# A change to a kernel

A Trainium2 kernel in raw Bass. Each change is traced through the code before it is run; then its result is given, and at the end why.

## The inputs

From the reference program:

~~~python
D_MODEL = 2048
BATCH = 1
SEQ = 256
DEPTH = 1
DEC_BATCH = 8
DEC_SEQ = 1
PAST_LEN = 1024
PAGE_SIZE = 128
N_ATTN_HEADS = 16
HEAD_DIM = 64
ATTN_WIDTH = N_ATTN_HEADS * HEAD_DIM
MOBA_BLOCK = 256
MOBA_TOPK = 3
Q_SWEEP = 16
D_INNER = D_MODEL
SSM_HEADDIM = 64
N_SSM_HEADS = D_INNER // SSM_HEADDIM
N_SSM_GROUPS = 8
D_STATE = 128
CONV_WIDTH = 4
CONV_DIM = D_INNER + 2 * N_SSM_GROUPS * D_STATE
SSD_CHUNK = 128
D_FF = -(-8 * D_MODEL // (3 * 256)) * 256
EPS = 1e-6
IN_PROJ_DIM = 3 * ATTN_WIDTH + D_INNER + CONV_DIM + N_SSM_HEADS + 2 * D_MODEL
kernel_name = "moba_mamba2_gated_parallel_decoder_step"
_drawn_inputs = setup_inputs
def setup_inputs(seed: int = 0) -> dict:
    key = jax.random.key(seed)
    ks = jax.random.split(key, 28)
    f32 = jnp.float32
    n_pages = PAST_LEN // PAGE_SIZE
    n_used = DEC_BATCH * n_pages
    n_phys = n_used + (n_used + 3) // 4
    def nrm(k, shape, scale=1.0):
        return scale * jax.random.normal(k, shape, f32)
    def gain(k, n):
        return 1.0 + 0.05 * jax.random.normal(k, (DEPTH, n), f32)
    page_table = jax.random.permutation(ks[6], n_phys)[:n_used].reshape(DEC_BATCH, n_pages).astype(jnp.int32)
    dt0 = jnp.exp(jax.random.uniform(ks[11], (DEPTH, N_SSM_HEADS), f32, math.log(1e-3), math.log(1e-1)))
    dt_bias = dt0 + jnp.log(-jnp.expm1(-dt0))
    a_log = jnp.log(jax.random.uniform(ks[12], (DEPTH, N_SSM_HEADS), f32, 1.0, 16.0))
    return {
        "x_prompt": nrm(ks[0], (BATCH, SEQ, D_MODEL)),
        "x_sample": nrm(ks[1], (DEC_BATCH, DEC_SEQ, D_MODEL)),
        "cache_k": nrm(ks[2], (DEPTH, n_phys, PAGE_SIZE, N_ATTN_HEADS, HEAD_DIM)),
        "cache_v": nrm(ks[3], (DEPTH, n_phys, PAGE_SIZE, N_ATTN_HEADS, HEAD_DIM)),
        "state_conv": nrm(ks[4], (DEPTH, DEC_BATCH, CONV_WIDTH - 1, CONV_DIM)),
        "state_ssm": nrm(ks[5], (DEPTH, DEC_BATCH, N_SSM_HEADS, SSM_HEADDIM, D_STATE), 0.3),
        "page_table": page_table,
        "norm_mix_pre": gain(ks[7], D_MODEL),
        "w_in": nrm(ks[8], (DEPTH, D_MODEL, IN_PROJ_DIM), D_MODEL ** -0.5),
        "conv_w": nrm(ks[9], (DEPTH, CONV_WIDTH, CONV_DIM), CONV_WIDTH ** -0.5),
        "conv_b": nrm(ks[10], (DEPTH, CONV_DIM), 0.01),
        "dt_bias": dt_bias,
        "a_log": a_log,
        "d_skip": 1.0 + 0.05 * jax.random.normal(ks[13], (DEPTH, N_SSM_HEADS), f32),
        "ssm_norm": gain(ks[14], D_INNER),
        "w_attn_out": nrm(ks[15], (DEPTH, ATTN_WIDTH, D_MODEL), ATTN_WIDTH ** -0.5),
        "w_ssm_out": nrm(ks[16], (DEPTH, D_INNER, D_MODEL), D_INNER ** -0.5),
        "w_out": nrm(ks[17], (DEPTH, D_MODEL, D_MODEL), D_MODEL ** -0.5),
        "norm_mix_post": gain(ks[18], D_MODEL),
        "norm_ffn_pre": gain(ks[19], D_MODEL),
        "w_gate": nrm(ks[20], (DEPTH, D_MODEL, D_FF), D_MODEL ** -0.5),
        "w_up": nrm(ks[21], (DEPTH, D_MODEL, D_FF), D_MODEL ** -0.5),
        "w_down": nrm(ks[22], (DEPTH, D_FF, D_MODEL), D_FF ** -0.5),
        "norm_ffn_post": gain(ks[23], D_MODEL),
    }
def setup_inputs(seed=0):
    import zlib
    import numpy as np
    out = dict(_drawn_inputs(seed))
    spreads = {}
    factors = {'conv_b': 3.569}
    for name, (base, spread) in spreads.items():
        noise = np.random.default_rng([zlib.crc32(name.encode()), seed]).standard_normal(out[name].shape)
        drawn = base * np.exp(spread * noise) if base else spread * noise
        out[name] = __import__('jax').numpy.asarray(drawn.astype(out[name].dtype))
    for name, factor in factors.items():
        out[name] = (out[name] * factor).astype(out[name].dtype)
    return out
~~~

## The kernel

This version passes the check below. Parts that the changes do not touch are left out, as marked.

~~~python
import concourse.bass as bass
from concourse import mybir
from contextlib import ExitStack
fp32 = mybir.dt.float32
f32r = mybir.dt.float32r
i32 = mybir.dt.int32
ALU = mybir.AluOpType
ACT = mybir.ActivationFunctionType
AX = mybir.AxisListType
P = 128
D = 2048
KT = D // P
TP = 256
NB = 8
T = TP + NB
# ... lines 16 to 19 left out
SH = 32
NG = 8
NST = 128
XT = 16
# ... lines 24 to 28 left out
NPG = PAST // PG
# ... lines 30 to 35 left out
KG = 8
RING = 4
LOADS = 5
K_PACE = 1.58
NEGF = -float(2 ** 99)
def bass_hybrid_decoder_layer(nc, a, o):
    ctx = ExitStack()
    with ctx:
        def sem(name):
            return ctx.enter_context(nc.semaphore(name))
        base = (nc.sbuf_base + 63) // 64 * 64
        room = [base]
        def keep(name, shape, dt=fp32):
            n = 4
            for s in shape[1:]:
                n *= s
            t = nc.alloc_sbuf_tensor_at(name, shape, dt, offset=room[0])
            room[0] += (n + 63) // 64 * 64
            return t
        raw = keep("raw", [P, LOADS, KG, 256])
        w_lo = nc.alloc_sbuf_tensor_at("w_lo", [P, LOADS, KG, 256], f32r, offset=base)
        w_hi = keep("w_hi", [P, RING, KG, P], f32r)
        ident = keep("ident", [P, P])
        ones = keep("ones", [P, P])
        upper = keep("upper", [P, P])
        cmask = keep("cmask", [P, TP])
        dmask = keep("dmask", [P, 64])
# ... lines 63 to 68 stand in the diff
        dskip = keep("dskip", [P, XT])
        heads_c = keep("heads_c", [SH, 4])
        pages = keep("pages", [1, NB * NPG], i32)
        nsum = keep("nsum", [P, 4, 4])
        nsd = keep("nsd", [P, 4, 4])
        nrs = keep("nrs", [P, 4, 4])
        sq = keep("sq", [P, 2, T])
        tmp = keep("tmp", [P, 2, T])
        att_st = keep("att_st", [P, 2, 8])
# ... lines 78 to 85 left out
        K = 1024
        TB = T * 4
        x_hi = at("x_hi", [P, KT, T], f32r, 0)
        x_lo = at("x_lo", [P, KT, T], f32r, KT * TB)
# ... lines 90 to 143 left out
        xtok = at("xtok", [P, 3, D], fp32, U0)
# ... lines 145 to 149 left out
        dsk = at("dsk", [P, SH], fp32, U0 + 41 * K)
# ... lines 151 to 183 left out
        y1 = at("y1", [P, 2, D], fp32, 0)
        ftok = at("ftok", [P, 2, 3 * 512], fp32, 16 * K)
        f_blocks = at("f_blocks", [P, 4, TP], fp32, 28 * K)
        y1s = at("y1s", [P, P], fp32, E0)
# ... lines 188 to 197 left out
        gemm_ps = [ctx.enter_context(nc.psum_tensor(f"gemm{n}", [P, 512], fp32)) for n in range(4)]
# ... lines 199 to 205 left out
        x1_spill = nc.dram_tensor("x1_spill", [T, D], fp32, kind="Internal").ap()
# ... lines 207 to 292 left out
        UN = [196, 198, 199, 201, 202, 204, 205, 206]
        STATE = [130 + 9 * m // 4 for m in range(4 * NB)]
        FS = [B_FF + 12 + 5 * m for m in range(4 * NB)]
# ... lines 296 to 303 stand in the diff
            "bc_turned bc_out bp_done bd_cp s2_dec s2_sum st_sum st_mul z_tanh u_done qb_in k_mul k_red sm_pe max_dve "
# ... lines 305 to 312 stand in the diff
         xdt_done, m_done, y_done, xw_done, fin_out, bc_turned, bc_out, bp_done, bd_cp, s2_dec, s2_sum, st_sum, st_mul, z_tanh,
         u_done, qb_in, k_mul, k_red, sm_pe, max_dve, p_sub, p_exp, p_sum, p_done, v_mm, vm_done,
         vs_mm, v_cp, smp_cp, own_done, us_done, un_sq, un_add, un_mm, un_sd, un_mul, u_hi, u_lo, a_hi_done, a_lo_done, ao_sum, ao_hi, ao_lo, sq_done, tk_acc, tk_sum,
         tk_tr, ts_dve, ts_pe, ts_act, tk_turned, tk_put, tk_back, tk_sd, m_x1, x1_back, x1_out, x1_in, r2_sd, r2_diag, r2_mm, ff_tanh, ff_prod, ff_hi,
         ff_lo, yo_done, y_out, dve_self, act_self, gp_self) = [sem(n) for n in names]
        free_out = [sem(f"free_out{n}") for n in range(2)]
        gs_out = [sem(f"gs_out{n}") for n in range(2)]
        ct_out = sem("ct_out")
        loaded = [sem(f"loaded{s}") for s in range(LOADS)]
        x_in = [sem(f"x_in{c}") for c in range(3)]
# ... lines 323 to 327 left out
        def rounded(b):
            return w_ff[:, b - EARLY[0]] if b in EARLY else w_hi[:, b % RING]
        def wait(eng, s, v):
            if v > 0:
                eng.wait_ge(s, v)
        def then(eng, ins, s, v):
            ins.then_inc(s, 1)
            eng.wait_ge(s, v)
# ... lines 336 to 370 left out
        def value_slot(m, half, e):
            i = (4 * m + 2 * half + e) % 6
# ... lines 373 to 379 left out
                return side[2][:, 0:P]
            return side[c][:, :] if j == 3 else ftok[:, c, j * 512:(j + 1) * 512]
        p_last_o = at_pair["o", 7]
# ... lines 383 to 388 stand in the diff
        @block.sync
        def _(sp):
            sp.dma_start(xtok[0:NB, 2, :], a["x_sample"][:, 0, :]).then_inc(x_in[2], 16)
            for c in range(2):
                sp.dma_start(xtok[:, c, :], a["x_prompt"][0, c * P:(c + 1) * P, :]).then_inc(x_in[c], 16)
            def row_stores(b):
                if b == ROWS[0] + 3:
                    sp.wait_ge(row_cp, 1)
                    sp.dma_start(q_row.rearrange("b (t d) -> (b t) d", d=P), srow[:, 0, :]).then_inc(q_put, 16)
                for w, (name, t, put) in enumerate((("k", k_blocks, k_out), ("v", v_blocks, v_out))):
                    if b == ROWS[2 + 2 * w] - 1:
                        sp.wait_ge(kv_turned, 2 * w + 2)
# ... lines 401 to 405 left out
                    if b == ROWS[2 + 2 * w] + 4:
                        sp.wait_ge(row_cp, w + 2)
                        dst = o[name + "_sample"][0, :, 0].rearrange("b (t h) d -> (b t) (h d)", h=2)
                        sp.dma_start(dst, srow[:, 1 + w, :]).then_inc(put, 16)
                if b == ROWS[4] + 8:
                    sp.wait_ge(v_out, KV_OUT)
                    for c in range(2):
                        src = o["v_prompt"][0, 0, c * P:(c + 1) * P].rearrange("s h d -> s (h d)")
                        sp.dma_start(vtok[:, c, :], src).then_inc(v_back, 16)
# ... lines 415 to 419 left out
            def conv_state(b):
                if b == 2:
# ... lines 422 to 424 left out
                    for q in range(4):
                        sp.dma_start(state_b[32 * q:32 * q + 3 * NB], by_block[q]).then_inc(state_in, 16)
            def key_loads(b):
                for m in range(NB * NPG):
# ... lines 429 to 431 left out
                    if m == 0:
                        sp.wait_ge(vecs_in, 64)
                        sp.wait_ge(spre_done, 1)
                        sp.wait_ge(q_put, 16)
                    if g == 0:
                        wait(sp, k_mul, NPG * (n - 1) + 1)
                        sp.dma_start(qb[:, n % 2, :], q_row[n, :].partition_broadcast(P)).then_inc(qb_in, 16)
# ... lines 439 to 514 left out
            def decay_rows(b):
# ... lines 516 to 525 left out
                for g in range(NG):
                    if b == SSD[g]:
                        if g == 0:
                            sp.wait_ge(pv_mm, AT)
                            sp.wait_ge(v_out, KV_OUT)
                        wait(sp, y_mm, g)
                        four = ac_row[4 * g:4 * g + 4]
                        sp.dma_start(dec_a[:, :, :], four.partition_broadcast(P)).then_inc(r_in, 16)
                        sp.dma_start(dec_b[:, :, :], four[:, P:TP].partition_broadcast(P)).then_inc(r_in, 16)
            def tail_stores(b):
                if b == CT_AT + 5:
                    sp.wait_ge(ct_turned, 1)
                    for dst, rows in ((o["conv_prompt"][0, 0], slice(0, 3)), (o["conv_sample"][0, :, 2], slice(3, 3 + NB))):
                        by_block = dst.rearrange("w (t q j) -> q t w j", q=4, j=32)
                        for q in range(4):
                            sp.dma_start(by_block[q], tails_b[32 * q:32 * q + 32, rows, :]).then_inc(ct_out, 16)
            def x_again(b):
                if b == B_O + 8:
                    sp.wait_ge(ao_lo, KT)
                    for c in range(2):
                        sp.dma_start(x1tok[:, c, :], a["x_prompt"][0, c * P:(c + 1) * P, :]).then_inc(x1_back, 16)
                    sp.dma_start(x1s, a["x_sample"][:, 0, :].rearrange("b (t p) -> (b t) p", p=P)).then_inc(x1_back, 16)
                if b == B_FF + 10:
                    sp.wait_ge(m_x1, 10)
                    sp.wait_ge(ts_dve, 3)
                    for c in range(2):
                        sp.dma_start(x1_spill[c * P:(c + 1) * P, :], x1tok[:, c, :]).then_inc(x1_out, 16)
                    sp.dma_start(x1_spill[TP:T, :].rearrange("b (t p) -> (b t) p", p=P), x1s).then_inc(x1_out, 16)
                if b == B_DN + 8:
                    sp.wait_ge(x1_out, 48)
                    sp.wait_ge(ff_lo, FT)
                    sp.wait_ge(mm_done, B_DN)
                    for c in range(2):
                        sp.dma_start(y1[:, c, :], x1_spill[c * P:(c + 1) * P, :]).then_inc(x1_in, 16)
                    sp.dma_start(y1s[:, :], x1_spill[TP:T, :].rearrange("b (t p) -> (b t) p", p=P)).then_inc(x1_in, 16)
            def turned_rows(b):
                for n, (b0, step) in enumerate(((B_O, 8), (B_DN, 24))):
                    for j in range(3):
                        d, cols = b - b0 - step * (j + 1), slice(j * 512, (j + 1) * 512)
                        if d == 2:
                            sp.wait_ge(tk_turned, 6 * n + 2 * j + 2)
                            rows = tok_rows[n, j].rearrange("(c i) (t q e) -> q i t c e", i=32, q=4, e=32)
                            src = f_blocks if n else m_blocks[:, 4 * j:4 * j + 4]
                            for q in range(4):
                                sp.dma_start(rows[q], src[32 * q:32 * q + 32].rearrange("i t (c e) -> i t c e", e=32))\
                                    .then_inc(tk_put, 16)
                        if d == 4:
                            sp.wait_ge(tk_put, 64 * (3 * n + j + 1))
                            dst = ftok if n else mtok
                            sp.dma_start(dst[:, 0:2, cols], tok_rows[n, j].rearrange("(c p) d -> p c d", p=P))\
                                .then_inc(tk_back, 16)
# ... lines 577 to 589 left out
            for n in range(LOADS):
                if n == 0:
                    dst, src = weights(0)
                    sp.dma_start(dst[:, :, 0:P], src[:, :, 0:P]).then_inc(raw_first, 16)
                    sp.dma_start(dst[:, :, P:2 * P], src[:, :, P:2 * P]).then_inc(loaded[0], 16)
                    continue
                if n == 1:
                    sp.wait_ge(rows_in, 16 * 6)
                    sp.wait_ge(wrow_in, 16)
                sp.dma_start(*weights(n)).then_inc(loaded[n], 16)
            for b in range(END):
                wait(sp, mm_done, b)
                side_work(b)
            for n, (j, c) in enumerate(y_order):
                if n == len(y_order) - 2:
                    continue
                cols = slice(j * 512, (j + 1) * 512)
                sp.wait_ge(yo_done, n + 1)
                if c < 2:
                    sp.dma_start(o["y_prompt"][0, c * P:(c + 1) * P, cols], y1[:, c, cols]).then_inc(y_out, 16)
                else:
                    sp.dma_start(o["y_sample"][:, 0, :].rearrange("b (t p) -> (b t) p", p=P), y1s[:, :]).then_inc(y_out, 16)
            for s in range(2):
                sp.wait_ge(s2_out[s], 16 * 2 * NB)
# ... lines 614 to 622 stand in the diff
            def made_one(ins):
                made[0] += 1
                then(gp, ins, consts_made, made[0])
            def drained(ins):
                made[1] += 1
                then(gp, ins, gp_self, made[1])
            made_one(gp.memset(ident[:, :], 0.0))
            made_one(gp.affine_select(out=ident[:, :], in_=ident[:, :], compare_op=ALU.not_equal, fill=1.0, base=0,
# ... lines 631 to 641 stand in the diff
            drained(gp.affine_select(out=cmask[:, P:TP], in_=cmask[:, P:TP], compare_op=ALU.is_ge, fill=NEGF, base=0,
                                     pattern=[[-1, P]], channel_multiplier=1))
            drained(gp.memset(dmask[:, :], 0.0))
            drained(gp.affine_select(out=dmask[:, :], in_=dmask[:, :], compare_op=ALU.is_equal, fill=NEG, base=0,
# ... lines 646 to 649 left out
                                         pattern=[[-sign * 32, 4]], channel_multiplier=sign))
            drained(gp.memset(hmask[:, :], 0.0))
            drained(gp.memset(sc_end[:, :], 0.0))
            for off in (0, 32, 72, 104):
# ... lines 654 to 661 stand in the diff
                drained(gp.tensor_copy(dskip[rows, :], dsk[rows, h:SH:2]))
            gp.wait_ge(cst_turned, 1)
            gp.wait_ge(rows_cp, 3)
            olds = state_t[:, :, 0:3 * NB].rearrange("p t (b w) -> p t b w", w=3)
            for w in range(3):
                k = conv_k[:, w, :].unsqueeze(2).to_broadcast([P, CT, NB])
                drained(gp.tensor_tensor(out=sp_w[:, w], in0=olds[:, :, :, w], in1=k, op=ALU.mult))
            drained(gp.tensor_tensor(out=sp_w[:, 0], in0=sp_w[:, 0], in1=sp_w[:, 1], op=ALU.add))
            drained(gp.tensor_tensor(out=sp_w[:, 0], in0=sp_w[:, 0], in1=sp_w[:, 2], op=ALU.add))
            bias = conv_bias[:, :].unsqueeze(2).to_broadcast([P, CT, NB])
            then(gp, gp.tensor_tensor(out=spre[:, :, :], in0=sp_w[:, 0], in1=bias, op=ALU.add), spre_done, 1)
# ... lines 673 to 685 left out
            def ends(b):
                for g in range(NG):
                    d = b - SSD[g]
                    if d == 5:
# ... lines 690 to 697 left out
                        gp.tensor_tensor(out=by_head(xw[:, :]), in0=by_head(xw1[:, 0]), in1=w, op=ALU.mult)\
                            .then_inc(xw_done, 1)
                    if d == 6:
                        gp.wait_ge(xdt_done, 2 * g + 2)
                        w = dend[:, 1, 4 * g:4 * g + 4].unsqueeze(2).to_broadcast([P, 4, HD])
                        gp.tensor_tensor(out=by_head(xw1[:, 1]), in0=by_head(xdt[:, 1]), in1=w, op=ALU.mult)\
# ... lines 704 to 708 left out
        def _(act):
            def func(out, in_, f=ACT.Copy, **kw):
                return nc.scalar.activation(out, in_, f, **kw)
            self_count = [0]
            def drained(ins):
                self_count[0] += 1
                then(act, ins, act_self, self_count[0])
            def first_rounding(b):
                blk = blocks[b]
# ... lines 718 to 723 stand in the diff
                    act.wait_ge(a_lo_done, AT)
                    act.wait_ge(mm_done, B_O)
                if b not in EARLY:
                    wait(act, mm_done, b - RING + 1)
                func(rounded(b)[:, 0:blk.kts], raw[:, s, 0:blk.kts, blk.n * P:(blk.n + 1) * P]).then_inc(hi_done, 1)
            def next_loads(b):
                for n in first_free.get(b, ()):
                    wait(act, mm_done, b - RING + 1)
                    act.dma_start(*weights(n)).then_inc(loaded[n % LOADS], 16)
            def hi_half(b, blk):
# ... lines 734 to 739 left out
                if b == EARLY[0]:
                    first_rounding(EARLY[1])
                    first_rounding(EARLY[2])
# ... lines 743 to 749 stand in the diff
                    .then_inc(h_hi, 1)
            for n, g in enumerate(("norm_mix_pre", "norm_mix_post", "norm_ffn_pre", "norm_ffn_post", "ssm_norm")):
                act.dma_start(cst_v[n * XT:(n + 1) * XT, :], a[g][0].rearrange("(k p) -> k p", p=P)).then_inc(rows_in, 16)
            act.dma_start(cst_v[5 * XT:7 * XT, :], a["conv_b"][0].rearrange("(k p) -> k p", p=P)).then_inc(rows_in, 16)
            act.dma_start(cst_w[:, :], a["conv_w"][0].rearrange("n (k p) -> (n k) p", p=P)).then_inc(wrow_in, 16)
            act.wait_ge(consts_made, 3)
            func(nsd[:, 3, 3:4], eps[:, 0:1], ACT.Sqrt)
            act.wait_ge(x_sum2, 1)
            func(nsd[0:NB, 0, 2:3], nsum[0:NB, 0, 2:3], ACT.Sqrt, bias=eps[0:NB, 0:1], scale=1.0 / D).then_inc(x_sd, 1)
            act.wait_ge(x_in[0], 16)
            drained(func(junk[:, 0, 0:1024], xtok[:, 0, 0:1024], ACT.Square, accum_out=nsum[:, 0, 0:1]))
# ... lines 761 to 783 stand in the diff
                    act.wait_ge(rows_cp, 3)
            def token_rows(b):
                if b in ROWS[0::2]:
# ... lines 787 to 790 left out
                if b == ROWS[0] + 4:
                    act.wait_ge(row_tr, 1)
                    func(srow[:, 0, :], side[0][0:64, 0:P]).then_inc(row_cp, 1)
                for w in (1, 2):
                    if b == ROWS[2 * w] + 4:
                        act.wait_ge(row_tr, w + 1)
                        func(srow[:, w, :], side[2][0:64, 0:P]).then_inc(row_cp, 1)
            def time_steps(b):
                if b == DT + 2:
                    act.wait_ge(vecs_in, 64)
# ... lines 801 to 804 left out
                    func(heads_c[:, 2:3], heads_c[:, 1:2], ACT.Exp).then_inc(dt_act, 1)
# ... lines 806 to 950 left out
            def evac(pr, i, p):
                par = p % 2
                for n in range(pr.halves):
# ... lines 954 to 996 left out
                    elif pr.kind == "up":
                        act.wait_ge(ff_prod, t + 1)
                        func(g_hi[:, t, :], glu[:, 2, n, :]).then_inc(ff_hi, 1)
                if pr.kind == "ao":
                    for n in range(2):
                        t = 2 * i + n
                        act.wait_ge(ao_sum, t + 1)
                        func(m_hi[:, t, :], gate_s[:, t, :], scale=0.5).then_inc(ao_hi, 1)
                if pr.kind == "o" and i == 7:
                    token_root(1, 1)
                    for k in range(KT):
                        h_hi_of(k, 2, 1)
                        if k == 0:
                            act.wait_ge(ts_dve, 4)
                            func(x_hi[:, :, TP:T], hs).then_inc(ts_act, 1)
# ... lines 1012 to 1039 left out
            act.dma_start(o["y_prompt"][0, c * P:(c + 1) * P, j * 512:(j + 1) * 512],
                          y1[:, c, j * 512:(j + 1) * 512]).then_inc(y_out, 16)
        @block.vector
        def _(dve):
            v = nc.vector
            self_count = [0]
            def drained(ins):
                self_count[0] += 1
                then(dve, ins, dve_self, self_count[0])
# ... lines 1049 to 1052 left out
            def mul(out, x, y):
                return v.tensor_tensor(out, x, y, ALU.mult)
            def stt(out, x, scalar, y, op0, op1, **kw):
                return v.scalar_tensor_tensor(out=out, in0=x, scalar=scalar, in1=y, op0=op0, op1=op1, **kw)
# ... lines 1057 to 1062 stand in the diff
            def lo_half(b, blk):
                if b in EARLY[1:] or b == EARLY[-1] + 1:
                    return
                if b != EARLY[0]:
                    second_rounding(b)
                if b == EARLY[0] - 1:
                    second_rounding(EARLY[0])
                if b == EARLY[0]:
                    second_rounding(EARLY[1])
# ... lines 1072 to 1078 stand in the diff
                stt(x_lo[:, k, 0:TP], h_bank[m][k % len(h_bank[m])][:, 0:TP], gains[:, gain, k:k + 1],
                    x_hi[:, k, 0:TP].bitcast(fp32), ALU.mult, ALU.subtract).then_inc(h_lo, 1)
            def token_rs(n):
                drained(v.reciprocal(nrs[:, n, 0:2], nsd[:, n, 0:2]))
            def sample_rs(n, rooted=0):
                wait(dve, ts_act, rooted)
                drained(v.reciprocal(nrs[:, n, 2:3], nsd[:, n, 2:3]))
            dve.wait_ge(x_in[2], 16)
# ... lines 1087 to 1119 stand in the diff
                    dve.wait_ge(dt_act, 4)
                    then(dve, v.tensor_scalar(dt_w[:, 3, :], dt_w[:, 5, :], heads_c[:, 0:1], 0.0, ALU.add, ALU.max),
                         dt_dve, 1)
                    then(dve, v.tensor_tensor(dt_w[:, 4, :], dt_w[:, 3, :], dt_w[:, 2, :], ALU.add), dt_dve, 2)
                    then(dve, v.tensor_scalar(dt_w[:, 5, :], dt_w[:, 4, :], heads_c[:, 2:3], -1.0, ALU.mult, ALU.mult),
# ... lines 1125 to 1128 left out
                if b == DT + 11:
                    dve.wait_ge(dt_pe, 2)
                    then(dve, v.tensor_copy(acum[:, :, :].rearrange("p c h -> p (c h)"), side[3][:, P:P + 2 * SH]),
                         dt_dve, 5)
                    v.tensor_tensor(dend[:, :, :].rearrange("p c h -> p (c h)"), side[3][:, P + 2 * SH:P + 4 * SH],
                                    acum[:, :, :].rearrange("p c h -> p (c h)"), ALU.subtract).then_inc(dt_dve, 1)
            def conv_state(b):
                if b == 12:
                    dve.wait_ge(state_in, 64)
                    v.transpose(state_t[:, :, :], state_b[:, :, :]).then_inc(cst_turned, 1)
            def token_rows(b):
                for m in range(1, 5):
                    if b == ROWS[m]:
                        half = (m - 1) % 2
                        all_freed(dve, "kv"[m // 3], 2 * half + 1)
                        src, dst, ts = (kT, vT)[m // 3], (k_blocks, v_blocks)[m // 3], slice(4 * half, 4 * half + 4)
                        v.transpose(dst[:, ts, :], src[:, ts, 0:TP]).then_inc(kv_turned, 1)
            def own_scores(b):
                if b == ROWS[2] + 6:
                    dve.wait_ge(row_cp, 2)
# ... lines 1149 to 1153 left out
                    drained(v.tensor_copy(own, dmask[:, :].unsqueeze(2).to_broadcast([P, 64, 2])))
                    v.tensor_tensor(own[0:64], own[0:64], own_s[:, :].unsqueeze(1).to_broadcast([64, 64, 2]), ALU.add)\
                        .then_inc(own_put, 1)
            def attention(b):
                for i in range(AT):
                    d = b - ATT - 5 * i
                    if d == 4:
                        dve.wait_ge(k_out, KV_OUT)
# ... lines 1162 to 1442 left out
            def evac(pr, i, p):
# ... lines 1444 to 1475 left out
                if pr.kind in ("o", "dn") and i < 7:
# ... lines 1477 to 1482 left out
                    if i < 6:
# ... lines 1484 to 1489 left out
                        v.transpose(dst, tmp[:, :, 0:TP]).then_inc(tk_turned, 1)
                    if i == 0:
                        wait(dve, tk_sum, done // 7)
                        v.tensor_tensor(acc[:, :], sq[:, 0, :], sq[:, 1, :], ALU.add).then_inc(tk_acc, 1)
                    else:
                        drained(v.tensor_tensor(sq[:, 0, :], sq[:, 0, :], sq[:, 1, :], ALU.add))
                        dve.wait_ge(tk_acc, done)
                        v.tensor_tensor(acc[:, :], acc[:, :], sq[:, 0, :], ALU.add).then_inc(tk_acc, 1)
                if pr.kind in ("o", "dn") and i == 7:
                    dve.wait_ge(sq_done, KT if pr.kind == "o" else 2 * KT)
                    rep = (mtok[:, 2, 2 * P:3 * P] if pr.kind == "o" else same[:, :]).rearrange("p (b t) -> p b t", t=KT)
                    cols = [x[:, TP:T].unsqueeze(2).to_broadcast([P, NB, KT]) for x in (acc[:, :], sq[:, 0, :], sq[:, 1, :])]
                    dve.wait_ge(tk_acc, 7 if pr.kind == "o" else 14)
# ... lines 1503 to 1505 left out
                    sample_columns(i).then_inc(ts_dve, 1)
                if pr.kind == "o" and i == 7:
                    second_norm()
                if pr.kind == "gate":
                    for n in range(2):
                        dve.wait_ge(mm_done, last_of[p][n] + 1)
                        mul(glu[:, 0, n, :], gemm_ps[2 * par + n][:, 0:T], r2b[:, :]).then_inc(free_out[par], 1)
                    for n in range(2):
                        dve.wait_ge(ff_tanh, 2 * i + n + 1)
                        last = marked(stt(glu[:, 1, n, :], glu[:, 1, n, :], 1.0, glu[:, 0, n, :], ALU.add, ALU.mult))
                    dve.wait_ge(dve_self, last)
                if pr.kind == "up":
                    if i == 8:
                        dve.wait_ge(x1_out, 48)
                    for n in range(2):
                        dve.wait_ge(mm_done, last_of[p][n] + 1)
                        then(dve, stt(glu[:, 2, n, :], gemm_ps[2 * par + n][:, 0:T], 0.5, r2b[:, :], ALU.mult, ALU.mult),
                             free_out[par], freed(p) - 1 + n)
                        mul(glu[:, 2, n, :], glu[:, 2, n, :], glu[:, 1, n, :]).then_inc(ff_prod, 1)
                    for n in range(2):
                        t = 2 * i + n
                        dve.wait_ge(ff_hi, t + 1)
                        v.tensor_tensor(g_lo[:, t, :], glu[:, 2, n, :], g_hi[:, t, :].bitcast(fp32), ALU.subtract)\
                            .then_inc(ff_lo, 1)
            def side_work(b):
# ... lines 1531 to 1542 left out
                new_states(b)
                sample_u(b)
                u_norm(b)
                conv_tails(b)
                attn_halves(b)
                ff_norm(b)
            drive(dve, lo_half, evac, side_work)
            dve.wait_ge(x1_in, 48)
            dve.wait_ge(tk_back, 96)
            dve.wait_ge(tk_sd, 2)
            token_rs(3)
            for j, c in y_order:
                cols = slice(j * 512, (j + 1) * 512)
                if c == 2:
                    sample_rs(3, 5)
                elif j == 3:
                    dve.wait_ge(tk_tr, 8)
                y = y1[:, c, cols] if c < 2 else y1s[:, :]
                stt(y, f_part(j, c), nrs[:, 3, c:c + 1], y, ALU.mult, ALU.add).then_inc(yo_done, 1)
        @block.tensor
        def _(pe):
            mm = nc.tensor.matmul
            def turn(out, in_):
                k = in_.shape[0]
                if in_.shape[-1] == P:
                    return nc.tensor.transpose(out, in_, ident[0:k, 0:k])
                return mm(out, in_, ident[0:k, 0:k], start=True, stop=True)
            def products(b, blk):
# ... lines 1571 to 1574 left out
                    if b % 2 == B_FF % 2:
                        fresh_products(b, blk)
                    return
                if b == 1:
# ... lines 1579 to 1585 stand in the diff
                if pr.kind == "ao" and fresh:
                    pe.wait_ge(a_lo_done, AT)
                for k in range(blk.kts):
                    x = blk.kg * KG + k
                    if fresh:
# ... lines 1591 to 1606 stand in the diff
                ins.then_inc(mm_done, 1)
            def fresh_products(b, blk):
                par = blk.p % 2
                if b == B_FF:
                    wait(pe, free_out[par], 2 * (blk.p // 2))
                pe.wait_ge(lo_done, b + 2)
                s = blk.load % LOADS
                for k in range(KG):
                    x = blk.kg * KG + k
                    pe.wait_ge(h_lo, KT + x + 1)
                    if x == 0:
                        pe.wait_ge(ts_dve, 5)
                    if x == 10:
                        pe.wait_ge(ts_act, 4)
                        mm(side[2][:, 130:132], same[:, :], part[:, 8:10], start=True, stop=True).then_inc(ts_pe, 1)
                    for n in range(2):
                        out, cols = gemm_ps[2 * par + n][:, 0:T], slice(n * P, (n + 1) * P)
                        mm(out, rounded(b + n)[:, k], x_hi[:, x], start=(x == 0), stop=False)
                        mm(out, rounded(b + n)[:, k], x_lo[:, x], start=False, stop=False)
                        ins = mm(out, w_lo[:, s, k, cols], x_hi[:, x], start=False, stop=(x == KT - 1))
                        if k == KG - 1:
# ... lines 1628 to 1640 stand in the diff
                pe.wait_ge(m_x1, 2 * (k // 4) + 4 if k else 2)
                for c in range(2):
                    ins = turn(bank[:, c * P:(c + 1) * P], x1tok[:, c, cols])
# ... lines 1644 to 1661 stand in the diff
                if b == ROWS[0]:
                    all_freed(pe, "q", 3)
                    pe.wait_ge(smp_cp, 1)
                    turn(side[0][0:64, 0:P], smp[:, 0, :]).then_inc(row_tr, 1)
                for w in (1, 2):
                    if b == ROWS[2 * w]:
                        pe.wait_ge(row_cp, w)
                        pe.wait_ge(smp_cp, w + 1)
                        turn(side[2][0:64, 0:P], smp[:, w, :]).then_inc(row_tr, 1)
            def time_steps(b):
                if b == DT + 3:
                    pe.wait_ge(dt_dve, 3)
                    for w in range(2):
                        for c in range(2):
                            ins = turn(side[3][:, (2 * w + c) * SH:(2 * w + c + 1) * SH], dt_w[:, 4 + w, c * P:(c + 1) * P])
# ... lines 1677 to 1688 left out
            def attention(b):
                for i in range(AT):
                    d = b - ATT - 5 * i
                    if d == 0:
                        pe.wait_ge(row_cp, 3)
# ... lines 1694 to 1709 left out
                    if d == 10:
                        pe.wait_ge(v_back, 32)
# ... lines 1712 to 1920 left out
~~~

## The check

Each version is built for the chip and then run in the instruction-level simulator with its race detector on. The run must end, and the outputs must be finite and agree with the reference within bounds. A version can fail by a data race, a semaphore race, a deadlock, NaN or inf, wrong values, a read of memory that it has not written, or a refusal by the build. The simulator fills memory that was never written with NaN and refuses most reads of bytes that still belong to an earlier tile.

## Change 1, to the kernel above

~~~diff
--- before.py
+++ after.py
@@ -63,6 +63,7 @@
         hmask = keep("hmask", [P, 8])
         bsel = keep("bsel", [P, 4])
         eps = keep("eps", [P, 1])
+        sdiag = keep("sdiag", [NB, NB])
         gains = keep("gains", [P, 5, KT])
         conv_k = keep("conv_k", [P, 4, CT])
         conv_bias = keep("conv_bias", [P, CT])
@@ -296,8 +297,8 @@
         K_AT = [30 + int(K_PACE * m) for m in range(NB * NPG)]
         V_AT = [x for four in VE for x in four]
         names = (
-            "hi_done lo_done mm_done rows_in vecs_in state_in cs_out consts_made cst_t rows_cp "
-            "x_sum2 x_sd x_rs x_half0 x_half1 xs_pe xs_dve xs_act wrow_in raw_first x_tr h_hi h_lo cst_turned row_tr row_cp kv_turned k_out v_out v_back q_put own_put "
+            "hi_done lo_done mm_done rows_in vecs_in state_in consts_made cst_t rows_cp "
+            "x_sum2 x_sd x_rs x_by_act x_by_dve first_hi first_lo xs_pe xs_dve xs_act wrow_in raw_first x_tr h_hi h_lo cst_turned row_tr row_cp kv_turned k_out v_out v_back q_put own_put "
             "dt_act dt_dve dt_pe spre_done conv_st conv_tanh xbc_done "
             "ct_turned s_mm s_max s_exp s_rcp s_norm pt_mm pt_cp pv_mm attn_cp gs_back rows_put r_in sc_in "
             "tr_mm cb_mm y_mm fin_mm e_done bt_cp fin_cp xdt_done m_done y_done xw_done fin_out "
@@ -305,8 +306,8 @@
             "p_sub p_exp p_sum p_done v_mm vm_done vs_mm v_cp smp_cp own_done us_done un_sq un_add un_mm un_sd un_mul u_hi u_lo "
             "a_hi_done a_lo_done ao_sum ao_hi ao_lo sq_done tk_acc tk_sum tk_tr ts_dve ts_pe ts_act tk_turned tk_put tk_back tk_sd m_x1 x1_back x1_out x1_in r2_sd "
             "r2_diag r2_mm ff_tanh ff_prod ff_hi ff_lo yo_done y_out dve_self act_self gp_self").split()
-        (hi_done, lo_done, mm_done, rows_in, vecs_in, state_in, cs_out, consts_made, cst_t, rows_cp,
-         x_sum2, x_sd, x_rs, x_half0, x_half1, xs_pe, xs_dve, xs_act, wrow_in, raw_first, x_tr, h_hi, h_lo, cst_turned, row_tr, row_cp, kv_turned, k_out, v_out, v_back, q_put,
+        (hi_done, lo_done, mm_done, rows_in, vecs_in, state_in, consts_made, cst_t, rows_cp,
+         x_sum2, x_sd, x_rs, x_by_act, x_by_dve, first_hi, first_lo, xs_pe, xs_dve, xs_act, wrow_in, raw_first, x_tr, h_hi, h_lo, cst_turned, row_tr, row_cp, kv_turned, k_out, v_out, v_back, q_put,
          own_put, dt_act, dt_dve, dt_pe, spre_done, conv_st,
          conv_tanh, xbc_done, ct_turned, s_mm, s_max, s_exp, s_rcp, s_norm, pt_mm, pt_cp, pv_mm, attn_cp,
          gs_back, rows_put, r_in, sc_in, tr_mm, cb_mm, y_mm, fin_mm, e_done, bt_cp, fin_cp,
@@ -383,6 +384,8 @@
         other = 2 * (p_last_o % 2)
         h_bank = [[side[0], side[1], side[2], side[3], gemm_ps[2], gemm_ps[3]],
                   [gemm_ps[other], gemm_ps[other + 1], side[3]]]
+        def x_slot(k):
+            return h_bank[0][k % 6][:, k % 12 // 6 * TP:k % 12 // 6 * TP + TP]
         sq_s = junk3[0:NB, :]
         xs_t = junk[:, 1, 0:KT * NB].rearrange("p (k b) -> p k b", b=NB)
         block = ctx.enter_context(nc.Block())
@@ -614,9 +617,8 @@
             sp.wait_ge(k_out, KV_OUT)
             sp.wait_ge(v_out, KV_OUT)
             sp.wait_ge(fin_out, 16 * NG)
-            sp.wait_ge(ct_out, 16 * 8)
+            sp.wait_ge(ct_out, 16 * 9)
             sp.wait_ge(y_out, 16 * 9)
-            sp.wait_ge(cs_out, 16)
         @block.gpsimd
         def _(gp):
             made = [0, 0]
@@ -631,11 +633,6 @@
                                       pattern=[[-1, P]], channel_multiplier=1))
             made_one(gp.memset(eps[:, :], EPS))
             made_one(gp.memset(ones[:, :], 1.0))
-            for n, g in enumerate(("dt_bias", "a_log")):
-                gp.dma_start(heads_c[:, n:n + 1], a[g][0].rearrange("(h o) -> h o", o=1)).then_inc(vecs_in, 16)
-            gp.dma_start(dsk[:, :], a["d_skip"][0].partition_broadcast(P)).then_inc(vecs_in, 16)
-            gp.dma_start(pages[0:1, :], a["page_table"].rearrange("b g -> (b g)").rearrange("(o n) -> o n", o=1))\
-                .then_inc(vecs_in, 16)
             drained(gp.affine_select(out=upper[:, :], in_=ones[:, :], compare_op=ALU.is_ge, fill=0.0, base=0,
                                      pattern=[[1, P]], channel_multiplier=-1))
             drained(gp.memset(cmask[:, :], 0.0))
@@ -654,8 +651,13 @@
                 drained(gp.affine_select(out=hmask[:, :], in_=hmask[:, :], compare_op=ALU.not_equal, fill=1.0,
                                          base=-off, pattern=[[-1, 8]], channel_multiplier=1))
             gp.wait_ge(loaded[0], 16)
+            for n, g in enumerate(("dt_bias", "a_log")):
+                gp.dma_start(heads_c[:, n:n + 1], a[g][0].rearrange("(h o) -> h o", o=1)).then_inc(vecs_in, 16)
+            gp.dma_start(dsk[:, :], a["d_skip"][0].partition_broadcast(P)).then_inc(vecs_in, 16)
+            gp.dma_start(pages[0:1, :], a["page_table"].rearrange("b g -> (b g)").rearrange("(o n) -> o n", o=1))\
+                .then_inc(vecs_in, 16)
             drained(gp.memset(state_b[:, :, :], 0.0))
-            gp.dma_start(o["conv_sample"][0, :, 0:2, :], a["state_conv"][0, :, 1:3, :]).then_inc(cs_out, 16)
+            gp.dma_start(o["conv_sample"][0, :, 0:2, :], a["state_conv"][0, :, 1:3, :]).then_inc(ct_out, 16)
             gp.wait_ge(vecs_in, 64)
             for h in range(2):
                 rows = slice(h * HD, (h + 1) * HD)
@@ -718,6 +720,9 @@
                 s = blk.load % LOADS
                 if b == 0:
                     act.wait_ge(raw_first, 16)
+                    func(w_hi[:, 0, 0:4], raw[:, 0, 0:4, 0:P]).then_inc(first_hi, 1)
+                    func(w_hi[:, 0, 4:KG], raw[:, 0, 4:KG, 0:P]).then_inc(hi_done, 1)
+                    return
                 elif blk.n == 0 or b == 1:
                     act.wait_ge(loaded[s], 16 * (blk.load // LOADS + 1))
                 if b == EARLY[0]:
@@ -743,7 +748,7 @@
                 next_loads(b)
             def x_first_hi(k):
                 act.wait_ge(x_tr, k + 1)
-                func(x_hi[:, k, 0:TP], h_bank[0][k % 6][:, 0:TP], scale=gains[:, 0, k:k + 1]).then_inc(h_hi, 1)
+                func(x_hi[:, k, 0:TP], x_slot(k), scale=gains[:, 0, k:k + 1]).then_inc(h_hi, 1)
             def h_hi_of(k, gain, m):
                 act.wait_ge(x_tr, KT * m + k + 1)
                 func(x_hi[:, k, 0:TP], h_bank[m][k % len(h_bank[m])][:, 0:TP], scale=gains[:, gain, k:k + 1])\
@@ -761,23 +766,23 @@
             act.wait_ge(x_sum2, 2)
             func(nsd[:, 0, 0:1], nsum[:, 0, 0:1], ACT.Sqrt, bias=nsum[:, 3, 0:1], scale=1.0 / D).then_inc(x_sd, 1)
             act.wait_ge(x_rs, 2)
-            func(xtok[:, 0, 0:1024], xtok[:, 0, 0:1024], scale=nrs[:, 0, 0:1]).then_inc(x_half0, 1)
+            func(xtok[:, 0, 0:1024], xtok[:, 0, 0:1024], scale=nrs[:, 0, 0:1]).then_inc(x_by_act, 1)
             act.wait_ge(x_in[1], 16)
             drained(func(junk[:, 0, 1024:2048], xtok[:, 1, 0:1024], ACT.Square, accum_out=nsum[:, 0, 1:2]))
+            act.wait_ge(cst_t, 1)
+            func(gains[:, :, :], gemm_ps[0][:, 0:5 * XT].rearrange("p (n k) -> p n k", k=XT)).then_inc(rows_cp, 1)
             act.wait_ge(x_sum2, 3)
             func(nsd[:, 0, 1:2], nsum[:, 0, 1:2], ACT.Sqrt, bias=nsum[:, 3, 1:2], scale=1.0 / D).then_inc(x_sd, 1)
-            func(xtok[:, 0, 1024:2048], xtok[:, 0, 1024:2048], scale=nrs[:, 0, 0:1]).then_inc(x_half0, 1)
-            act.wait_ge(cst_t, 1)
-            func(gains[:, :, :], gemm_ps[0][:, 0:5 * XT].rearrange("p (n k) -> p n k", k=XT)).then_inc(rows_cp, 1)
+            act.wait_ge(xs_dve, 2)
+            func(x_hi[:, :, TP:T], xs_t).then_inc(xs_act, 1)
             func(conv_bias[:, :], gemm_ps[0][:, 5 * XT:7 * XT], scale=0.5).then_inc(rows_cp, 1)
             def x_first(b):
-                if b == 0:
-                    act.wait_ge(xs_dve, 2)
-                    func(x_hi[:, :, TP:T], xs_t).then_inc(xs_act, 1)
                 if b < 3:
                     for k in range((0, 8, 14)[b], (8, 14, 16)[b]):
                         x_first_hi(k)
                 if b == 0:
+                    act.wait_ge(x_rs, 3)
+                    func(xtok[:, 1, 1024:2048], xtok[:, 1, 1024:2048], scale=nrs[:, 0, 1:2]).then_inc(x_by_act, 1)
                     act.wait_ge(cst_t, 2)
                     func(conv_k[:, :, :], gemm_ps[1][:, 0:P].rearrange("p (n k) -> p n k", k=CT), scale=0.5)\
                         .then_inc(rows_cp, 1)
@@ -1057,6 +1062,11 @@
             def second_rounding(b):
                 blk = blocks[b]
                 s, cols = blk.load % LOADS, slice(blk.n * P, (blk.n + 1) * P)
+                if b == 0:
+                    dve.wait_ge(first_hi, 1)
+                    v.tensor_tensor(w_lo[:, 0, 0:4, 0:P], raw[:, 0, 0:4, 0:P], w_hi[:, 0, 0:4].bitcast(fp32),
+                                    ALU.subtract).then_inc(first_lo, 1)
+                    return
                 dve.wait_ge(hi_done, b + 1)
                 v.tensor_tensor(w_lo[:, s, 0:blk.kts, cols], raw[:, s, 0:blk.kts, cols],
                                 rounded(b)[:, 0:blk.kts].bitcast(fp32), ALU.subtract).then_inc(lo_done, 1)
@@ -1072,7 +1082,7 @@
                     second_rounding(EARLY[2])
             def x_first_lo(k):
                 dve.wait_ge(h_hi, k + 1)
-                stt(x_lo[:, k, 0:TP], h_bank[0][k % 6][:, 0:TP], gains[:, 0, k:k + 1],
+                stt(x_lo[:, k, 0:TP], x_slot(k), gains[:, 0, k:k + 1],
                     x_hi[:, k, 0:TP].bitcast(fp32), ALU.mult, ALU.subtract).then_inc(h_lo, 1)
             def h_lo_of(k, gain, m):
                 dve.wait_ge(h_hi, KT * m + k + 1)
@@ -1087,33 +1097,40 @@
             stt(sq_s, xtok[0:NB, 2, :], 1.0, xtok[0:NB, 2, :], ALU.mult, ALU.mult,
                 accum_out=nsum[0:NB, 0, 2:3]).then_inc(x_sum2, 1)
             dve.wait_ge(x_sd, 1)
-            v.reciprocal(nrs[0:NB, 0, 2:3], nsd[0:NB, 0, 2:3]).then_inc(x_rs, 1)
+            then(dve, v.reciprocal(nrs[0:NB, 0, 2:3], nsd[0:NB, 0, 2:3]), x_rs, 1)
             dve.wait_ge(consts_made, 3)
+            v.tensor_scalar(sdiag[:, :], ident[0:NB, 0:NB], nrs[0:NB, 0, 2:3], None, ALU.mult).then_inc(xs_dve, 1)
             for c in range(2):
                 dve.wait_ge(x_in[c], 16)
                 half = xtok[:, c, 1024:2048]
                 drained(stt(junk2[:, c, :], half, 1.0, half, ALU.mult, ALU.mult, accum_out=nsum[:, 1, c:c + 1]))
                 v.tensor_scalar(nsum[:, 3, c:c + 1], nsum[:, 1, c:c + 1], 1.0 / D, eps[:, 0:1], ALU.mult, ALU.add)\
                     .then_inc(x_sum2, 1)
+                if c == 1:
+                    dve.wait_ge(rows_cp, 1)
+                    dve.wait_ge(xs_pe, 1)
+                    then(dve, v.tensor_tensor(xs_t, gemm_ps[1][:, P:2 * P].rearrange("p (k b) -> p k b", b=NB),
+                                              gains[:, 0, :].unsqueeze(2).to_broadcast([P, KT, NB]), ALU.mult), xs_dve, 2)
                 dve.wait_ge(x_sd, 2 + c)
                 then(dve, v.reciprocal(nrs[:, 0, c:c + 1], nsd[:, 0, c:c + 1]), x_rs, 2 + c)
                 if c == 0:
-                    v.tensor_scalar(xtok[0:NB, 2, :], xtok[0:NB, 2, :], nrs[0:NB, 0, 2:3], None, ALU.mult)\
-                        .then_inc(xs_dve, 1)
-            for n in range(2):
-                half = xtok[:, 1, n * 1024:(n + 1) * 1024]
-                v.tensor_scalar(half, half, nrs[:, 0, 1:2], None, ALU.mult).then_inc(x_half1, 1)
-            dve.wait_ge(rows_cp, 2)
-            dve.wait_ge(xs_pe, 1)
-            then(dve, v.tensor_tensor(xs_t, gemm_ps[1][:, P:2 * P].rearrange("p (k b) -> p k b", b=NB),
-                                      gains[:, 0, :].unsqueeze(2).to_broadcast([P, KT, NB]), ALU.mult), xs_dve, 2)
+                    half = xtok[:, 0, 1024:2048]
+                    v.tensor_scalar(half, half, nrs[:, 0, 0:1], None, ALU.mult).then_inc(x_by_dve, 1)
+            half = xtok[:, 1, 0:1024]
+            v.tensor_scalar(half, half, nrs[:, 0, 1:2], None, ALU.mult).then_inc(x_by_dve, 1)
+            dve.wait_ge(xs_act, 1)
+            v.tensor_tensor(x_lo[:, :, TP:T], xs_t, x_hi[:, :, TP:T].bitcast(fp32), ALU.subtract).then_inc(xs_dve, 1)
             def x_first(b):
                 if b == 0:
-                    dve.wait_ge(xs_act, 1)
-                    v.tensor_tensor(x_lo[:, :, TP:T], xs_t, x_hi[:, :, TP:T].bitcast(fp32), ALU.subtract)\
-                        .then_inc(xs_dve, 1)
-                if b < 3:
-                    for k in range((0, 8, 14)[b], (8, 14, 16)[b]):
+                    for k in range(4):
+                        x_first_lo(k)
+                    dve.wait_ge(hi_done, 1)
+                    v.tensor_tensor(w_lo[:, 0, 4:KG, 0:P], raw[:, 0, 4:KG, 0:P], w_hi[:, 0, 4:KG].bitcast(fp32),
+                                    ALU.subtract).then_inc(lo_done, 1)
+                    for k in range(4, 8):
+                        x_first_lo(k)
+                elif b < 3:
+                    for k in range((8, 14)[b - 1], (14, 16)[b - 1]):
                         x_first_lo(k)
             def time_steps(b):
                 if b == DT + 4:
@@ -1579,7 +1596,10 @@
                     pe.wait_ge(rows_cp, 3)
                 if b == first_of[blk.p]:
                     wait(pe, free_out[par], 2 * (blk.p // 2))
-                pe.wait_ge(lo_done, b + 1)
+                if b == 0:
+                    pe.wait_ge(first_lo, 1)
+                else:
+                    pe.wait_ge(lo_done, b + 1)
                 s, cols = blk.load % LOADS, slice(blk.n * P, (blk.n + 1) * P)
                 out = gemm_ps[2 * par + blk.n][:, 0:T]
                 fresh = pr.idx == 0 and blk.n == 0
@@ -1591,16 +1611,21 @@
                         if pr.kind == "q":
                             pe.wait_ge(h_lo, x + 1)
                             if x == 4:
+                                pe.wait_ge(lo_done, 1)
                                 pe.wait_ge(wrow_in, 16)
                                 turn(gemm_ps[1][:, 0:P], cst_w[:, :]).then_inc(cst_t, 1)
-                            if x + 6 < KT:
-                                x_turn(x + 6)
+                            if x < 2:
+                                x_turn(x + 6, 1)
                         if pr.kind == "so":
                             pe.wait_ge(u_lo, x + 1)
                         if pr.kind == "o":
                             pe.wait_ge(ao_lo, x + 1)
                         if pr.kind == "dn":
                             pe.wait_ge(ff_lo, x + 1)
+                    if b == 1:
+                        if k >= 3:
+                            x_turn(8 + k, 0)
+                        x_turn(8 + k, 1)
                     mm(out, rounded(b)[:, k], pr.hi[:, x], start=(x == 0), stop=False)
                     mm(out, rounded(b)[:, k], pr.lo[:, x], start=False, stop=False)
                     ins = mm(out, w_lo[:, s, k, cols], pr.hi[:, x], start=False, stop=(x == pr.kt - 1))
@@ -1628,13 +1653,14 @@
                             ins.then_inc(mm_done, 1)
                     if x + 3 < KT:
                         x1_turn(x + 3)
-            def x_turn(k):
-                bank, cols = h_bank[0][k % 6], slice(k * P, (k + 1) * P)
-                wait(pe, h_lo, k - 5)
-                pe.wait_ge(x_half0, k // 8 + 1)
-                turn(bank[:, 0:P], xtok[:, 0, cols])
-                pe.wait_ge(x_half1, k // 8 + 1)
-                turn(bank[:, P:2 * P], xtok[:, 1, cols]).then_inc(x_tr, 1)
+            def x_turn(k, c):
+                if c == 1 or k > 10:
+                    wait(pe, h_lo, k - 5)
+                by, half = ((x_by_act, 1), (x_by_dve, 2))[c] if k < 8 else ((x_by_dve, 1), (x_by_act, 2))[c]
+                pe.wait_ge(by, half)
+                ins = turn(x_slot(k)[:, c * P:(c + 1) * P], xtok[:, c, k * P:(k + 1) * P])
+                if c == 1:
+                    ins.then_inc(x_tr, 1)
             def x1_turn(k):
                 bank, cols = h_bank[1][k % 3], slice(k * P, (k + 1) * P)
                 wait(pe, h_lo, KT + k - 2 if k >= 3 else 0)
@@ -1644,18 +1670,22 @@
                 ins.then_inc(x_tr, 1)
             def warm(count):
                 for _ in range(count):
-                    mm(gemm_ps[3][:, 0:P], ident[:, :], ident[:, :], start=True, stop=True)
+                    mm(gemm_ps[3][:, 2 * P:3 * P], ident[:, :], ident[:, :], start=True, stop=True)
             pe.wait_ge(consts_made, 2)
             warm(16)
             pe.wait_ge(xs_dve, 1)
             for k in range(KT):
-                ins = turn(gemm_ps[1][:, P + k * NB:P + (k + 1) * NB], xtok[0:NB, 2, k * P:(k + 1) * P])
+                ins = mm(gemm_ps[1][:, P + k * NB:P + (k + 1) * NB], xtok[0:NB, 2, k * P:(k + 1) * P], sdiag[:, :],
+                         start=True, stop=True)
             ins.then_inc(xs_pe, 1)
+            warm(6)
             pe.wait_ge(rows_in, 16 * 6)
             turn(gemm_ps[0][:, 0:7 * XT], cst_v[:, :]).then_inc(cst_t, 1)
-            warm(3)
+            for k in range(11):
+                x_turn(k, 0)
+            warm(4)
             for k in range(6):
-                x_turn(k)
+                x_turn(k, 1)
             pe.wait_ge(rows_cp, 2)
             pe.wait_ge(xs_dve, 3)
             def token_rows(b):
~~~

### Trace

1. Hunks in order.
 - `sdiag` [8,8] fp32: 32 bytes, padded to 64.
 - Names: `cs_out`, `x_half0`, `x_half1` go; `x_by_act`, `x_by_dve`, `first_hi`, `first_lo` come.
 - `x_slot(k)`: bank `k % 6` of `h_bank[0]`, column half `k % 12 // 6`.
 - SP tail: `ct_out` waits 16*9, no `cs_out`.
 - GpSimd: four `vecs_in` DMAs move below `loaded[0]`; the `conv_sample` copy increments `ct_out`.
 - ACT: block 0's rounding splits in two; `x_first_hi` reads `x_slot`; prologue reordered; the second half of `xtok[:, 1]` is scaled in `x_first(0)`.
 - DVE: split second rounding; `x_first_lo`; `sdiag` replaces scaled sample rows; prologue reordered.
 - PE: split lo wait, `x_turn(k, c)`, b=1 turns, `warm` at columns 256:384 of `gemm_ps[3]`, sample matmuls by `sdiag`.

2. Names. String and tuple both read `consts_made, cst_t, rows_cp, x_sum2, x_sd, x_rs, x_by_act, x_by_dve, first_hi, first_lo, xs_pe`, so no name is shifted. Net one more semaphore. The printed names come to roughly 130 plus a few lists, below the 256 on the core, of which some are reserved; hidden lists are not counted. The 64 bytes of growth need no sum.

3. `ct_out`. One gp DMA (16) and eight SP DMAs (128) give 144 = 16*9. Could different increments meet the wait? Only the whole total meets it, so every transfer has landed. No other printed wait uses it.

4. `vecs_in` move. `loaded[0]` comes from SP's first loads, which do not wait on gp. The DMAs still precede `gp.wait_ge(vecs_in, 64)`, and `dsk` at U0+41K lies past the 24 KiB of `xtok`. Other readers wait for 64. No cycle.

5. Sample path. DVE computes `nrs[0:NB, 0, 2:3]` with `then(..., x_rs, 1)`, so the scalar has landed before `sdiag` reads it; `consts_made` 3 covers `ident`. PE waits `xs_dve` 1, then `mm(gemm_ps[1][:, 128+8k:...], xtok[0:8, 2, 128 cols], sdiag)`: K=8, M=128, N=8, giving x.T times diag(rs). That equals the former scaled transpose, both operands fp32. DVE waited on `x_in[2]`, so the rows have landed. PSUM is written by TensorE and both operands are in SBUF: legal.

6. Prologue waits across engines.
 - DVE c=0: `x_sum2` 2, `x_sd` 2, `x_rs` 2, then scales `xtok[:,0,1024:]`, `x_by_dve` 1.
 - ACT: `x_rs` 2, scales `xtok[:,0,:1024]`, `x_by_act` 1; Square of chunk 1; `cst_t` 1; gains, `rows_cp` 1; `x_sum2` 3; `x_sd` 3; `xs_dve` 2.
 - DVE c=1: `x_sum2` 3, then `rows_cp` 1 and `xs_pe` 1, `xs_dve` 2, `x_sd` 3, `x_rs` 3, `x_by_dve` 2, `xs_act` 1, `xs_dve` 3.
 - PE: `xs_dve` 1, `xs_pe`, `cst_t` 1, eleven c=0 turns, six c=1 turns, `rows_cp` 2, `xs_dve` 3.
 Is there a cycle? ACT needs `cst_t` 1, which PE gives after `sdiag` and the ACT-issued row DMAs, issued earlier. DVE needs `rows_cp` 1, which ACT gives without `x_sum2` 3. ACT then needs `xs_dve` 2, which DVE gives before it waits `x_sd` 3. No cycle.

7. Same-engine hazards, since the DRAIN does not make a read-after-write safe by the Trainium skill's VectorE page. `x_first_hi` on ACT uses `gains`, written by ACT: its wait on `xs_dve` 2 follows DVE's wait on `rows_cp` 1, so the write has completed. `xs_t` is closed by `then(..., xs_dve, 2)`. `nrs` for both chunks is closed by `then(..., x_rs, 2 + c)`. `nsum[:, 1]` is `drained`.

8. In-place scaling of `xtok`. DVE scales `xtok[:,1,0:1024]` that ACT squared: `x_sd` 3 comes after that drained Square. ACT scales `xtok[:,1,1024:]` that DVE squared: the DVE op was drained before `x_rs` 3. PE's sources: c=0 k<8 `x_by_act` 1; c=0 k>=8 `x_by_dve` 1; c=1 k<8 `x_by_dve` 2; c=1 k>=8 `x_by_act` 2. Each matches the half written, and each semaphore has one engine incrementing it.

9. `x_slot` banks. Could PE write one half of a bank while ACT or DVE reads the other? The PSUM page makes that a collision even at disjoint columns. The c=0 turns 0..10 all precede `x_turn(0, 1)`, the first `x_tr` increment, and the page says matmuls complete in program order; no reader is awake before. Turns (0..5, 1) hit six different banks. `x_turn(6, 1)` goes to bank 0 and waits `h_lo` 1: both readers of k=0 done. Middle: `x_turn(11, 0)` is k>10, waits `h_lo` 6, bank 5, k=5 read. `x_turn(12, 0)` waits `h_lo` 7, so k=6 in bank 0 is read as well as k=0. Last: `x_turn(15, 0)` waits `h_lo` 10, k=9 in bank 3 is done. ACT reaches slot k+6 only by `x_tr` k+7, itself after `h_lo` k+1, so ACT and DVE do not meet in a bank either.

10. `warm(4)` after the c=0 turns writes `gemm_ps[3]` columns 256:384, slot 11's c=0 columns. Does it destroy data? Slot 11 c=0 is issued only at b=1, k=3; slot 5 occupies 0:256. A start flag clears bits, not data. Safe.

11. Turn coverage. Prologue c=0: 0..10; c=1: 0..5. b=0: `if x < 2` gives (6,1), (7,1). b=1, k=0..7: (8..15, 1), and for k>=3 (11..15, 0). All 32, with 16 `x_tr` increments.

12. Block 0 split. ACT writes `w_hi[:,0,0:4]`, `first_hi`; then 4:8, `hi_done` 1. DVE subtracts 0:4 in place (`w_lo` lies on `raw`) after `first_hi`, then `first_lo`; 4:8 after `hi_done` 1, then `lo_done` 1. ACT's raw reads are finished in each half. PE reads k 0..3 after `first_lo`, and k=4 on after `lo_done` 1.

13. Is there a deadlock in that order? `drive` is left out. In the version before, `x_first(0)` needed `x_tr` 8, hence PE inside b=0, hence `lo_done` 1; so `lo_half(0)` already ran ahead of `x_first(0)`. Now: `first_lo`; `x_first_lo` 0..3 need only prologue turns; `lo_done` 1; then 4..7, needing turns 6 and 7 that PE issues at x=0,1. At x=4 PE waits `h_lo` 5, which follows `lo_done` 1. That `lo_half(1)` follows `x_first(0)` fits the per-block arguments, but is not printed.

14. Block 1. PE waits `rows_cp` 3; ACT gives it after h_hi 8, `x_rs` 3 and `cst_t` 2, all available from b=0 at x<=4. Then turns 14 and 15 need `h_lo` 9 and 10, from `x_first(1)` (k 8..13). The printed parts of `first_rounding`, `next_loads` and `lo_half` wait at b=1 only on `mm_done` b-RING+1, non-positive, or on loads and `hi_done`. Some side work is left out, none of it shown waiting on block 1's end. No cycle appears.

15. Other banks: b=0 writes `gemm_ps[0]` after `rows_cp` 2, and `cst_w` goes to `gemm_ps[1]` after `xs_dve` 3, when DVE has finished reading it. b=1 writes `gemm_ps[1]` after ACT's `conv_k` read. Banks 2 and 3 go to the next pair only after b=2's `h_lo` 16.

16. Weighing. No fault found. The riskiest new access is two slots sharing a bank; `wait(pe, h_lo, k - 5)` in `x_turn`, with the prologue ordering of c=0 turns, closes it. Remaining risk lies in the unprinted `drive` order. The forecast is a pass.

Verdict before the run: it passes the check (chance of passing: 86 in 100).

### Result

The version failed with a semaphore race.

~~~text
SemaphoreRace: SP (I-2376) increments semaphore 235:ct_out from 16 to 32 and is not ordered after Pool (I-25849)'s wait for it >= 16, which can be met by Pool (I-3170) (incremented it to 16) and also by this update: on hardware the wait may pass after either.
~~~

## Trying a fix

The message names a Pool wait for `ct_out` >= 16. No printed Pool line has it; likely it closes Pool's program for the DMAs that Pool issued. Pool's I-3170, the `conv_sample` copy that the change moved from `cs_out` to `ct_out`, raises the count from 0 to 16. SP's I-2376, one of the eight `conv_prompt`/`conv_sample` stores in `tail_stores`, raises it from 16 to 32. That store waits only for `ct_turned`, so its increment follows neither Pool's wait nor Pool's increment, and either transfer can meet the wait. Step 3 checked only the total of 144. A repair must order SP's stores after the copy's increment. A wait in `tail_stores` does so and keeps the shared semaphore, whereas restoring `cs_out` would need one more. No other printed semaphore was newly merged.

~~~diff
--- before.py
+++ after.py
@@ -539,4 +539,5 @@
                 if b == CT_AT + 5:
                     sp.wait_ge(ct_turned, 1)
+                    sp.wait_ge(ct_out, 16)
                     for dst, rows in ((o["conv_prompt"][0, 0], slice(0, 3)), (o["conv_sample"][0, :, 2], slice(3, 3 + NB))):
                         by_block = dst.rearrange("w (t q j) -> q t w j", q=4, j=32)
~~~

SP's eight increments now follow the wait that Pool's copy alone can meet, so they are ordered after the increment that Pool's own wait counts. The total stays 144 for the last wait. The copy is issued in Pool's prologue and needs nothing from the tail stores, so the new wait closes no cycle. What remains is a second fault that the race hid, in the reordered prologue or the left-out `drive` order. Chance of passing: 86 in 100.

The patched version stopped with an error in the simulator.

~~~text
RuntimeError: Attempt to update semaphore #235 ct_out but it's being used by a software dma
~~~

### A second try, on top of the first

The run shows that the first patch fell short: the race is no longer reported, but `ct_out` still has two kinds of writer. The message says that semaphore 235, `ct_out`, is being used by a software DMA when something else updates it. Pool's `conv_sample` copy is a software DMA, by the Trainium skill's DMA page, and takes it to 16; SP's eight tail stores then update the same semaphore. Ordering them does not change that, so the merge itself is the fault. The copy needs a semaphore that only Pool's DMAs raise. `vecs_in` is one: four Pool DMAs bring it to 64. Issued after `gp.wait_ge(vecs_in, 64)`, the copy brings it to 80, after every increment that a wait for 64 counts. SP then ends on `ct_out` 128 and `vecs_in` 80, with no added semaphore.

~~~diff
--- before.py
+++ after.py
@@ -539,5 +539,4 @@
                 if b == CT_AT + 5:
                     sp.wait_ge(ct_turned, 1)
-                    sp.wait_ge(ct_out, 16)
                     for dst, rows in ((o["conv_prompt"][0, 0], slice(0, 3)), (o["conv_sample"][0, :, 2], slice(3, 3 + NB))):
                         by_block = dst.rearrange("w (t q j) -> q t w j", q=4, j=32)
@@ -619,5 +618,6 @@
             sp.wait_ge(v_out, KV_OUT)
             sp.wait_ge(fin_out, 16 * NG)
-            sp.wait_ge(ct_out, 16 * 9)
+            sp.wait_ge(ct_out, 16 * 8)
+            sp.wait_ge(vecs_in, 16 * 5)
             sp.wait_ge(y_out, 16 * 9)
         @block.gpsimd
@@ -659,6 +659,6 @@
                 .then_inc(vecs_in, 16)
             drained(gp.memset(state_b[:, :, :], 0.0))
-            gp.dma_start(o["conv_sample"][0, :, 0:2, :], a["state_conv"][0, :, 1:3, :]).then_inc(ct_out, 16)
             gp.wait_ge(vecs_in, 64)
+            gp.dma_start(o["conv_sample"][0, :, 0:2, :], a["state_conv"][0, :, 1:3, :]).then_inc(vecs_in, 16)
             for h in range(2):
                 rows = slice(h * HD, (h + 1) * HD)
~~~

`ct_out` is again raised by SP alone and `vecs_in` by Pool alone, so the refused mixture is gone. Every printed wait for `vecs_in` asks for 64, and the fifth increment comes after the four that it counts, so none is made ambiguous. The last wait for 80 needs all five transfers. The copy touches only DRAM, so its later place endangers no tile. A left-out wait on `vecs_in`, or a hidden fault in the prologue, remains possible. Chance of passing: 85 in 100.

The patched version passed the check.

The pass confirms the second try: `ct_out` is raised by SP's DMAs alone, `vecs_in` by Pool's alone. That cures the fault, though the patched version was not run on a chip. Given up are the merge into `ct_out` and the copy's place ahead of `gp.wait_ge(vecs_in, 64)`; the semaphore saved stays saved. The first try's account of where Pool's wait comes from is a guess, and no run settles it. Its sentence that a repair must order SP's stores after the copy's increment is wrong: the patch that passed leaves them unordered and separates the semaphores.

## Why change 1 failed

Two rules decide the case. The first comes from the first message: a wait that two unordered updates can meet is a race. The Trainium skill's DMA page warns likewise that two in-flight DMAs sharing a semaphore can satisfy a wait early.

The second comes from the run of the first try: while a software DMA uses a semaphore, the simulator refuses an update of it from elsewhere. Ordering SP's stores after the Pool copy therefore was not enough. The two had to be on separate semaphores, as they were before the change, when `cs_out` carried the copy alone.

The patched version puts the copy on `vecs_in`, which only Pool's DMAs raise. Its increment is ordered after the four that each printed wait for 64 counts, so those waits stay unambiguous.

On a chip, Pool's wait could pass before its copy lands, but SP's `sp.wait_ge(ct_out, 16 * 9)` still needs all 144. Whether anything relies on Pool's wait is not printed, so harm is unclear (not run).

The trace in hindsight. Step 3 went wrong. It asked the right question, then closed it with "Only the whole total meets it" and "No other printed wait uses it". Both are true of the printed text, but the step tested SP's final 144 alone and treated one safe wait as clearing the shared semaphore. That nothing ordered SP's stores after the Pool copy was readable, together with the removal of `cs_out`, which had kept a Pool-issued DMA apart from SP's. Asking what happens to a wait at Pool's own value of 16 would have exposed the race. The refusal to share a semaphore with a software DMA showed only in the run of the first try.

Step 16 consequently said "No fault found" and ranked the PSUM slots as the riskiest place. The recounted numbers hold: 16 + 128 = 144, a net gain of one semaphore, 32 turns with 16 `x_tr` increments, and the `h_lo` thresholds of step 9.

To carry over. When a change merges a Pool-issued DMA's semaphore with one that SP's DMAs raise, an exact final total does not clear it. A wait for Pool's own 16 may exist although no printed line shows it, and ordering the updates is not enough for the simulator: keep a software DMA's semaphore to the DMAs of Pool.
